# A change to a kernel

A Trainium2 kernel in raw Bass. Each change is traced through the code before it is run; then its result is given, and at the end why.

## The inputs

From the reference program:

~~~python
D_MODEL = 1024
BATCH = 1
SEQ = 256
DEPTH = 2
CTX_LEN = 256
GRID_W = 64
EPS = 1e-6
NA_HEADS = 8
NA_HEAD_DIM = 64
NA_WIDTH = NA_HEADS * NA_HEAD_DIM
NA_WIN_ROWS = 8
NA_WIN_COLS = 16
ROPE_THETA = 10000.0
ROT_HALF = NA_HEAD_DIM // 2
HG_HEADS = 4
HG_KEY_DIM = 128
HG_VAL_DIM = 128
HG_KEY_WIDTH = HG_HEADS * HG_KEY_DIM
HG_VAL_WIDTH = HG_HEADS * HG_VAL_DIM
HG_CHUNK = 64
GATE_FLOOR = 1e-30
IN_WIDTH = 3 * NA_WIDTH + 3 * HG_KEY_WIDTH + 2 * HG_VAL_WIDTH + 2 * D_MODEL
N_EXPERTS = 16
N_GROUPS = 4
EXPERTS_PER_GROUP = N_EXPERTS // N_GROUPS
TOP_K = 2
EXPERT_FF = 512
MASK_VALUE = -1e9
kernel_name = "hybrid_na_hgrn2_grouped_moe_dit"
_drawn_inputs = setup_inputs
def setup_inputs(seed: int = 0) -> dict:
    key = jax.random.key(seed)
    ks = jax.random.split(key, 24)
    D = D_MODEL
    def nrm(k, shape, scale):
        return jax.random.normal(k, shape, jnp.float32) * scale
    return {
        'x': nrm(ks[0], (BATCH, SEQ, D), 1.0),
        'c': nrm(ks[1], (BATCH, D), 1.0),
        'ctx': nrm(ks[2], (BATCH, CTX_LEN, D), 1.0),
        'c_ctx': nrm(ks[3], (D,), 1.0),
        'w_ada': nrm(ks[4], (DEPTH, D, 6 * D), 0.5 * D ** -0.5),
        'b_ada': nrm(ks[5], (DEPTH, 6 * D), 0.02),
        'norm1_g': 1.0 + nrm(ks[6], (DEPTH, D), 0.02),
        'w_in': nrm(ks[7], (DEPTH, D, IN_WIDTH), D ** -0.5),
        'na_rel_bias': nrm(ks[8], (DEPTH, NA_HEADS, 2 * NA_WIN_ROWS - 1, 2 * NA_WIN_COLS - 1), 0.1),
        'hg_lower_fwd': nrm(ks[9], (DEPTH, HG_KEY_WIDTH), 0.1),
        'hg_lower_bwd': nrm(ks[10], (DEPTH, HG_KEY_WIDTH), 0.1),
        'hg_norm_g': 1.0 + nrm(ks[11], (DEPTH, HG_VAL_DIM), 0.02),
        'w_na_o': nrm(ks[12], (DEPTH, NA_WIDTH, D), NA_WIDTH ** -0.5),
        'w_hg_o': nrm(ks[13], (DEPTH, HG_VAL_WIDTH, D), HG_VAL_WIDTH ** -0.5),
        'w_out': nrm(ks[14], (DEPTH, D, D), D ** -0.5),
        'norm2_g': 1.0 + nrm(ks[15], (DEPTH, D), 0.02),
        'w_router': nrm(ks[16], (D, N_EXPERTS), D ** -0.5),
        'router_bias': nrm(ks[17], (N_EXPERTS,), 0.01),
        'w_gate': nrm(ks[18], (DEPTH, N_EXPERTS, D, EXPERT_FF), D ** -0.5),
        'w_up': nrm(ks[19], (DEPTH, N_EXPERTS, D, EXPERT_FF), D ** -0.5),
        'w_down': nrm(ks[20], (DEPTH, N_EXPERTS, EXPERT_FF, D), EXPERT_FF ** -0.5),
        'final_g': 1.0 + nrm(ks[21], (D,), 0.02),
    }
def setup_inputs(seed=0):
    import zlib
    import numpy as np
    out = dict(_drawn_inputs(seed))
    spreads = {}
    factors = {'norm1_g': 3.862,
     'na_rel_bias': 6.673,
     'hg_lower_fwd': 5.843,
     'hg_lower_bwd': 8.0,
     'hg_norm_g': 4.19,
     'final_g': 7.61,
     'norm2_g': 3.032}
    for name, (base, spread) in spreads.items():
        noise = np.random.default_rng([zlib.crc32(name.encode()), seed]).standard_normal(out[name].shape)
        drawn = base * np.exp(spread * noise) if base else spread * noise
        out[name] = __import__('jax').numpy.asarray(drawn.astype(out[name].dtype))
    for name, factor in factors.items():
        out[name] = (out[name] * factor).astype(out[name].dtype)
    return out
~~~

## The kernel

This version passes the check below. Parts that the changes do not touch are left out, as marked.

~~~python
import itertools
import numpy as np
import concourse.bass as bass
from concourse import mybir
from contextlib import ExitStack
D = 1024
SEG = 256
TOK = 2 * SEG
DEPTH = 2
P = 128
KT = D // P
GRID_W = 64
# ... lines 13 to 17 left out
N_EXPERTS = 16
# ... lines 19 to 21 left out
SLOTS = 4
# ... lines 23 to 42 left out
C_IDENT, C_ONES, C_ROT, C_COS, C_SIN, C_WMUL, C_WNEG, C_IOTA, C_BEFORE = 0, 128, 256, 384, 640, 896, 960, 1024, 1152
C_N = 1280
def build(nc, A, out, stop=99):
    f32, f32r, u8, i32 = mybir.dt.float32, mybir.dt.float32r, mybir.dt.uint8, mybir.dt.int32
    ALU, ACT, AX = mybir.AluOpType, mybir.ActivationFunctionType, mybir.AxisListType
    V, S, G, T = nc.vector, nc.scalar, nc.gpsimd, nc.tensor
    at = [(nc.sbuf_base + 31) // 32 * 32]
# ... lines 50 to 69 left out
    pick2 = fixed("pick2", [P, 8])
    pick_expert = fixed("pick_expert", [P, N_EXPERTS])
# ... lines 72 to 87 left out
    epsv = fixed("epsv", [P, 1])
    unused_std = scraps[:, 2:3]
# ... lines 90 to 95 left out
    ident = const[:, C_IDENT:C_IDENT + P]
# ... lines 97 to 217 left out
    GATE, UP, DOWN = range(3)
    LANE = ((5, 1), (0, 3), (2, 4))
    LANES = SLOTS + 2
    slab_at = [ring_at + 16 * KB * i for i in range(SLOTS)] + [A0 + 92 * KB, A0 + 76 * KB]
    assert slab_at[4] + 16 * KB <= nc.sbuf_usable_end
    FIRST, AGAIN = (6, 7, 0, 1, 2, 3, 4, 5, 8), tuple(range(LANES))
    LATE_ORDER = [(0, GATE), (0, UP)]
    for e in range(1, N_EXPERTS):
# ... lines 226 to 231 stand in the diff
    gap_slab = [fixed(f"gap_slab{i}", [P, SLOT], offset=A0 + (24, 44, 60)[i] * KB) for i in range(3)]
    square_late = fixed("square_late", [P, 2 * KT, SEG], offset=A0)
# ... lines 234 to 238 left out
    which = fixed("which", [P, 4, 2, N_EXPERTS], offset=A0 + 28 * KB)
# ... lines 240 to 251 left out
    token_table = nc.dram_tensor("token_table", (TOK, D), f32, kind="Internal").ap()
    skew_table = nc.dram_tensor("skew_table", (DEPTH, P, NA_HEADS * 8 * GRID_W), f32, kind="Internal").ap()
    expert_table = nc.dram_tensor("expert_table", (N_EXPERTS * DEALT, D), f32, kind="Internal").ap()
    names = """const_loaded vec_loaded x_loaded tables_loaded bias_loaded out_stored psum_ready side_ready blanks_ready cond_ready
        pick2_ready ada_row ada_mod
# ... lines 257 to 264 left out
        group_picked group_weighted hidden_ready upper_kept group_spread rstd_ready gated cols_kept hidden_kept lower_kept hi_kept lo_kept first_half_spent first_halves_there sums_turned early_rows late_rows
# ... lines 266 to 272 left out
    with ExitStack() as ctx:
        sem = {n: ctx.enter_context(nc.semaphore(n)) for n in names}
        slot_full = [ctx.enter_context(nc.semaphore(f"slot_full{i}")) for i in range(len(FIRST))]
# ... lines 276 to 280 left out
        def slot_of(key):
            return loads.index(key)
# ... lines 283 to 286 left out
        for l in range(DEPTH):
# ... lines 288 to 300 left out
            for ph, n in ((2 * l, N_EXPERTS), (2 * l + 1, (OVER_ROUNDS, 3)[l] * N_EXPERTS)):
# ... lines 302 to 304 left out
                keys = [("moe", ph, e, k) for e, k in (LATE_ORDER if ph == 2 else [(e, k) for e in range(n) for k in range(3)])]
                loads += keys
                turn = (None, tuple(range(SLOTS)), FIRST, AGAIN)[ph]
# ... lines 308 to 310 left out
        def full(key):
            n = slot_of(key)
            return slot_full[lane[n]], 16 * lane[:n + 1].count(lane[n])
        def loads_before(ph):
            b = slot_of(("moe", ph, 0, 0))
            counts = [lane[:b].count(i) for i in range(len(FIRST))]
# ... lines 317 to 365 left out
        spent_by = ((("gate_done", 1), ("up_done", 1), ("y_done", 2)),
# ... lines 367 to 369 left out
        def total(ph, i, name, e, k):
            per = signals[name]
            static = sum(worth(p, name) for p in range(max(1, ph // 2 * 2), ph)) + 4 * per + per * e + k
            return sem[name], (static if i is None else i * (4 * per) + static)
# ... lines 374 to 383 left out
        def close_phase(engine, who, ph):
            for name in signalled_by[ph // 2][who]:
                engine.wait_ge(*total(ph, None, name, phases[ph][1] - 1, signals[name]))
# ... lines 387 to 484 left out
        def dealt(x, k, half=None):
            y = x.rearrange("p (k c) -> p k c", k=k)
            return y if half is None else y[:, :, half * P // 2:(half + 1) * P // 2]
        def in_turn(x, k):
            return x.rearrange("p (c k) -> p k c", k=k)
        def halves(x, h):
# ... lines 491 to 493 left out
        def _(pe):
            def open_bank(key, who, side=False, at=None):
                if side and at is not None:
# ... lines 497 to 499 left out
                elif at is not None:
# ... lines 501 to 513 left out
                if in_bank[b] is not None:
# ... lines 515 to 523 left out
            pe.wait_ge(sem["const_loaded"], 16)
            pe.wait_ge(sem["cond_ready"], 1)
            def ada_rows(n, at=None, side=False):
                g, slabs = ada_group(n)
                first, last = n == slabs[0], n == slabs[-1]
                key = ("ada", g)
                pe.wait_ge(*full(ada_loads[n]))
                w = ada_place(n).rearrange("p (k n) -> p k n", k=KT)
                if first:
                    open_bank(key, "ada_row", at=at, side=side)
                elif side:
                    sides[0] += 1
                    ready[key] = (ready[key][0], sides[0], "side_ready")
                else:
                    jobs[0] += 1
                    ready[key] = (ready[key][0], jobs[0], "psum_ready")
                o = bank[ready[key][0]]
                a = COND_AT - 2 * slabs.index(n)
                for k in range(KT):
                    r = 32 * (k % 4)
                    mm = T.matmul(o[r:r + 32, :], cond[:, k, a:a + 32], w[:, k, :], start=(first and k < 4),
                                  stop=(last and k >= 4))
                mm.then_inc(sem["side_ready" if side else "psum_ready"], 1)
                if n >= len(front_slab):
                    slot_spent[slot_of(ada_loads[n])] = (sem["psum_ready"], jobs[0])
            def ada_turn(n, at=None, side=False):
# ... lines 550 to 552 left out
                if g == 0:
                    pe.wait_ge(sem["pick2_ready"], 2)
                for j in range(4):
                    mm = T.matmul(o[:, 8 * j:8 * j + 8], adarow[:, g % 2, j * P:(j + 1) * P], pick2[:],
# ... lines 557 to 566 left out
            def spread_rstd(count, lo):
# ... lines 568 to 572 left out
                for t in range(lo // P, 4):
                    mm = T.matmul(o[:, t * P:(t + 1) * P], token_rstd[:, t:t + 1].to_broadcast([P, P]), ident, start=True, stop=True)
                mm.then_inc(sem["psum_ready"], 1)
            def tokens_by_halves(l, s, who, hi, lo, there=None):
                outs = [open_bank(("in", l, s, t), who) for t in range(4)]
                for k in range(KT):
                    key, _, w_low, w_high = near_row(l, s, k)
                    pe.wait_ge(sem["way_high"], way_no(l, s, k))
                    for x, name in ((hi, "tile_high"), (lo, "tile_low")):
                        if there is not None:
                            pe.wait_ge(sem[name], there + k + 1)
                        for t, o in enumerate(outs):
                            mm = T.matmul(o[:, :], x(k, t), w_high[:], start=(k == 0 and x is hi), stop=False)
# ... lines 586 to 592 left out
            def features_by_halves(l, s, who, hi, lo, there=None, first=0, beside=None):
# ... lines 594 to 596 left out
                for k in range(KT):
                    key, _, w_low, w_high = near_row(l, s, k)
                    pe.wait_ge(sem["way_high"], way_no(l, s, k))
                    for x, name in ((hi, "tile_high"), (lo, "tile_low")):
                        if there is not None:
                            pe.wait_ge(sem[name], there + k + 1)
                        for c, o in enumerate(outs):
                            mm = T.matmul(o[:, first:TOK], w_high[:, c * P:(c + 1) * P], x(k), start=(k == 0 and x is hi),
# ... lines 605 to 619 left out
            for l in range(DEPTH):
                if stop <= 10 * l + 1:
                    break
                lo = 0 if l == 0 else SEG
# ... lines 624 to 632 stand in the diff
                        if k == 0:
                            ada_rows(1, 2, side=True)
                            ada_rows(3, 2, side=True)
# ... lines 636 to 739 left out
                if l == 0:
                    ada_rows(4)
                    ada_rows(5)
# ... lines 743 to 884 left out
                def x_as_rows(half):
                    for t in range(2):
# ... lines 887 to 889 left out
                        for j in range(4):
                            mm = T.matmul(bank[b][:, j * P:(j + 1) * P], xT[:, 4 * half + j, SEG + t * P:SEG + (t + 1) * P],
                                          ident, start=(j == 0), stop=False)
# ... lines 893 to 895 left out
                if l == 1:
                    pe.wait_ge(sem["pick2_ready"], 4)
# ... lines 898 to 911 left out
                if l == 0:
                    pe.wait_ge(sem["pick2_ready"], 3)
# ... lines 914 to 1037 left out
                def join_tokens():
# ... lines 1039 to 1056 left out
                    def spread_segments():
# ... lines 1058 to 1060 left out
                        for sg in range(2):
                            pe.wait_ge(sem["rstd_found"], stds_before(2) + sg + 1)
                            for t in range(2 * sg, 2 * sg + 2):
                                mm = T.matmul(o[:, t * P:(t + 1) * P], token_rstd[:, t:t + 1].to_broadcast([P, P]), ident,
# ... lines 1065 to 1071 left out
                    for t in range(4):
# ... lines 1073 to 1077 left out
                        for d in range(KT):
                            c = d % 2 * SEG + t % 2 * P
                            mm = T.transpose(bank[t // 2 * 4 + d // 2][:, c:c + P], tok_rows[0][:, t, d * P:(d + 1) * P], ident)
# ... lines 1081 to 1084 left out
                def experts(ph):
# ... lines 1086 to 1093 left out
                    def turn_pick(i, e):
                        pe.wait_ge(*total(ph, i, "spread_ready", e - 1, 1))
                        for t in tiles:
                            mm = T.transpose(bank[4][:, t * P:(t + 1) * P], pickw[:, e % 2, t, :], ident)
                        mm.then_inc(sem["pickw_turned"], 1)
                    def turn_rows(i, e):
                        for half in range(2):
                            pe.wait_ge(*total(ph, i, "rows_ready", e, half + 1))
                            for j in range(4):
                                d = 4 * half + j
                                mm = T.transpose(bank[2 + half][:, j * P:(j + 1) * P], picked_rows[:, d * P:(d + 1) * P],
                                                 ident)
# ... lines 1106 to 1153 left out
                    def expert(i, e, last):
# ... lines 1155 to 1162 left out
                        for j in range(4):
                            mm = T.transpose(bank[5][:, j * P:(j + 1) * P], acts[:, j * P:(j + 1) * P], ident)
# ... lines 1165 to 1189 left out
                def narrow_experts(ph):
                    filled = loads_before(ph)
                    def weights(i, e, g):
                        m = LATE_ORDER.index((e, g)) if ph == 2 else 3 * e + g
                        turn = FIRST if ph == 2 else AGAIN
                        at = turn[m % len(turn)]
# ... lines 1196 to 1202 stand in the diff
                        for k in parts:
                            d = 2 * (e % 4) + k
# ... lines 1205 to 1209 left out
                    def turn_pairs(i, e):
                        pe.wait_ge(*total(ph, i, "group_weighted", e + 3, 1))
                        for pair in range(2):
                            for n, t in enumerate(tiles):
                                mm = T.transpose(bank[2][:, pair * SEG + n * P:pair * SEG + (n + 1) * P],
                                                 pickw4[:, t, pair * P:(pair + 1) * P], ident)
                        mm.then_inc(sem["pairs_turned"], 4)
                    def into_hidden(i, e, n):
                        pe.wait_ge(*total(ph, i, "cols_kept", e - e % 4 + 3, 1))
                        gate, up = weights(i, e, 0), weights(i, e, 1)
# ... lines 1220 to 1225 stand in the diff
                            if ph == 2 and e == 0 and k == KT // 2 - 1:
                                mm.then_inc(sem["first_half_spent"], 1)
                        mm.then_inc(sem["hidden_done"], 1)
                    def turn_hidden(i, e):
                        pe.wait_ge(*total(ph, i, "hidden_ready", e, 1))
                        pe.wait_ge(*total(ph, i, "hidden_kept", e - 1, 1))
                        if i is not None:
                            T.transpose(bank[1][:, 3 * P:4 * P], ident, ident)
                        for j in range(4):
                            mm = T.transpose(bank[1][:, j * 64:(j + 1) * 64], hidden[64:128, j * P:(j + 1) * P],
                                             ident[64:128, 64:128])
# ... lines 1237 to 1247 left out
                    def scatter(i, e, n, last=False, halves=(0, 1)):
                        pe.wait_ge(*total(ph, i, "group_spread", e - e % 4 + 3, 1))
                        for half in halves:
                            pe.wait_ge(*total(ph, i, "hi_kept", e, half + 1))
                            for t in range(2):
                                w = 512 // len(pair_hi[half])
                                for c, part in enumerate(pair_hi[half]):
                                    T.matmul(bank[4 + 2 * half + t][:, c * w:(c + 1) * w], spread4[:, n, e % 4 // 2, t * P:(t + 1) * P],
                                             part[:], start=False, stop=False)
# ... lines 1257 to 1265 left out
                        elif halves[-1] == 1:
                            mm.then_inc(sem["pairs_scattered"], 2)
                    open_phase(pe, "pe", ph)
                    if ph % 2 == 0:
# ... lines 1270 to 1274 left out
                        for e in range(N_EXPERTS):
# ... lines 1276 to 1284 left out
                            if e > 2:
                                p = e - 3 - (e - 3) % 2
                                scatter(None, p, p // 4 % 2, halves=((e - 3) % 2,))
# ... lines 1288 to 1293 left out
                        scatter(None, N_EXPERTS - 4, 1, halves=(1,))
# ... lines 1295 to 1312 left out
                else:
                    scatter = narrow_experts(2)
                pe.wait_ge(sem["crowd_ready"], l + 1)
                crowded = pe.value_load(crowd_int[0:1, 0:1])
                with pe.If(crowded > dealt_first[l]):
# ... lines 1318 to 1320 left out
                    else:
                        scatter(None, N_EXPERTS - 2, 1)
                        close_phase(pe, "pe", 2)
                        narrow_experts(3)
                        for n in range(4):
                            T.matmul(bank[4 + n][:, 0:64], ones[0:64, :], ident[0:64, 64:128], start=False, stop=True)\
                             .then_inc(sem["sums_done"], 1)
                with pe.Else():
                    if l == 1:
                        scatter(None, N_EXPERTS - 2, 1, last=True)
                        close_phase(pe, "pe", 2)
                    skip_phase(pe, "pe", 2 * l + 1)
                for ph in ((1,), (2, 3))[l]:
                    for m in range(3 * phases[ph][1]):
                        e, kind = LATE_ORDER[m] if ph == 2 else (m // 3, m % 3)
                        name, k = spent_by[l][kind]
                        slot_spent[slot_of(("moe", ph, 0, 0)) + m] = total(ph, None, name, e, k)
                if l == 0:
# ... lines 1339 to 1342 left out
                    continue
            if stop > 30:
                idle_products(bank[0][:, 0:SEG], 4)
                for b in range(4):
                    pe.wait_ge(sem["early_rows"], b // 2 + 1)
                    pe.wait_ge(sem["late_rows"], b // 2 + 1)
                    for k in range(2):
                        for t in range(2):
                            mm = T.transpose(bank[b][:, k * SEG + t * P:k * SEG + (t + 1) * P],
                                             y_rows[:, t, (2 * b + k) * P:(2 * b + k + 1) * P], ident)
                    mm.then_inc(sem["sums_turned"], 1)
        @block.sync
        def _(sp):
            sp.dma_start(vec[:], A["vec"]).then_inc(sem["vec_loaded"], 16)
            sp.dma_start(xT[:], A["xT"].rearrange("(k p) n -> p k n", p=P)).then_inc(sem["x_loaded"], 16)
            sp.dma_start(const[:], A["const"]).then_inc(sem["const_loaded"], 16)
# ... lines 1359 to 1366 left out
            def fill(n):
                src, k = source(loads[n])
                sp.dma_start(ring[:, lane[n], :].rearrange("p (k n) -> p k n", k=k), src)\
                    .then_inc(slot_full[lane[n]], 16)
            flat = [A[w].rearrange("l e (p k) n -> (l e) p k n", p=P) for w in ("w_gate", "w_up", "w_down")]
            by_pairs = A["w_down"].rearrange("l e (h p j) n -> (l e) p h j n", h=2, j=2)
            def fill_first(m, part=None):
                at, (e, kind) = FIRST[m % len(FIRST)], LATE_ORDER[m]
                k = (KT, KT, 4)[kind]
                ks = slice(0, k) if part is None else slice(part * k // 2, (part + 1) * k // 2)
                there = sem["first_halves_there"] if part == 0 else slot_full[at]
                sp.dma_start(narrow_slab[at][:].rearrange("p (k n) -> p k n", k=k)[:, ks, :], flat[kind][N_EXPERTS + e][:, ks, :])\
                    .then_inc(there, 16)
            def fill_front(n):
                sp.dma_start(front_slab[n][:].rearrange("p (k n) -> p k n", k=KT), source(ada_loads[n])[0])\
                    .then_inc(slot_full[FRONT_LANE + n], 16)
# ... lines 1383 to 1395 left out
            for l in range(DEPTH):
# ... lines 1397 to 1401 left out
                while n < gap_loads:
# ... lines 1403 to 1416 left out
                    if loads[n] == ("in", 1, 11):
                        sp.wait_ge(sem["og_ready"], 8)
                        for m in range(2):
                            fill_first(m)
# ... lines 1421 to 1425 left out
                def fill_expert(m, expert):
# ... lines 1427 to 1429 left out
                    sp.dma_start(to.rearrange("p (k n) -> p k n", k=k), src).then_inc(slot_full[s], 16)
                def fill_spent(ph, i, e, m):
                    name, k = spent_by[l][(m - (SLOTS, LANES)[l]) % 3]
                    sp.wait_ge(*total(ph, i, name, e + (m - (SLOTS, LANES)[l]) // 3, k))
                def fill_slab(e, kind):
                    to, (there, _) = expert_slab(e, kind)
                    if kind == DOWN:
                        sp.dma_start(to[:].rearrange("p (h j n) -> p h j n", h=2, j=2), by_pairs[e]).then_inc(there, 16)
                    else:
                        sp.dma_start(to[:].rearrange("p (k n) -> p k n", k=KT), flat[kind][e]).then_inc(there, 16)
# ... lines 1440 to 1446 left out
                if l == 0:
# ... lines 1448 to 1452 left out
                    for e, kind in ((0, GATE), (0, UP), (1, GATE), (0, DOWN), (1, UP), (1, DOWN)):
                        i = LANE[kind][e]
                        if (e, kind) == (0, DOWN):
                            fill_gap(10)
                        if (e, kind) == (1, UP):
# ... lines 1458 to 1465 left out
                        elif i == LANE[GATE][0]:
# ... lines 1467 to 1470 left out
                        fill_slab(e, kind)
                    def refill(e, kind, over, count):
                        if e + 2 < N_EXPERTS:
                            sp.wait_ge(sem[over], count)
                            fill_slab(e + 2, kind)
                    first_after = {lane[slot_of(("in", 1, s))]: slot_of(("in", 1, s)) for s in (3, 4, 5, 6)}
                    first_lane = lane[slot_of(("in", 1, 3))]
                    for e in range(-1, N_EXPERTS):
                        if e + 1 < N_EXPERTS:
                            refill(e + 1, GATE, "up_over", e + 2)
                            refill(e + 1, UP, "up_over", e + 2)
                        if e >= 0:
                            refill(e, DOWN, "down_over", 2 * e + 2)
# ... lines 1484 to 1490 left out
                    for i in range(SLOTS):
                        if i != first_lane:
                            sp.sem_inc(slot_full[i], 16)
                else:
                    for m in range(2, 3 * N_EXPERTS):
                        at = FIRST[m % len(FIRST)]
                        if m >= len(FIRST):
                            if m == AT_HALF[0]:
                                sp.wait_ge(sem["first_half_spent"], 1)
                                for early in AT_HALF:
                                    fill_first(early, 0)
                            e, kind = LATE_ORDER[m - len(FIRST)]
                            name, k = spent_by[l][kind]
# ... lines 1504 to 1508 left out
                        elif at == FIRST[-1]:
                            sp.wait_ge(sem["h_ready"], KT * 4)
# ... lines 1511 to 1516 stand in the diff
                with sp.If(crowded > dealt_first[l]):
                    if l == 0:
                        for i in range(SLOTS):
                            sp.wait_ge(slot_full[i], 16 * loads_before(1)[i])
# ... lines 1521 to 1532 left out
                with sp.Else():
                    for i in range((SLOTS, LANES)[l]):
                        sp.wait_ge(slot_full[i], 16 * loads_before(2 * l + 1)[i])
                        sp.sem_inc(slot_full[i], 16 * 3 * phases[2 * l + 1][1] // (SLOTS, LANES)[l])
                        if l == 0 and i == first_lane:
                            sp.sem_inc(slot_full[i], 16)
# ... lines 1539 to 1544 left out
            if stop <= 30:
                for i in range(LANES):
                    sp.wait_ge(slot_full[i], 16 * lane[:n].count(i))
# ... lines 1548 to 1556 left out
        def _(act):
# ... lines 1558 to 1570 left out
            def norm(key, count, lo, tail, ahead=None):
                act.wait_ge(sem["blanks_ready"], 2)
                S.activation(unused_std[:], epsv[:], ACT.Sqrt)
# ... lines 1574 to 1587 left out
            def finish_norm(key, count, lo):
# ... lines 1589 to 1591 left out
                S.activation(token_std[:, lo // P:4], result(key)[:, lo // P:4], ACT.Sqrt, scale=1.0 / D, bias=epsv[:, 0:1])\
# ... lines 1593 to 1606 left out
            def head_std(l, h, lo):
                act.wait_ge(*is_ready(("oms", l, h)))
                S.activation(std_of(l, h), result(("oms", l, h))[:, lo:TOK], ACT.Sqrt, scale=1.0 / P,
                             bias=epsv[:, 0:1]).then_inc(sem["hg_std"], 1)
# ... lines 1611 to 1613 left out
            for l in range(DEPTH):
# ... lines 1615 to 1947 left out
                def join_tokens():
                    for t in range(4):
                        if t == 3:
                            S.activation(unused_std[:], epsv[:], ACT.Sqrt)
# ... lines 1952 to 1962 left out
                def segment_std(sg):
# ... lines 1964 to 1966 left out
                    S.activation(token_std[:, 2 * sg:2 * sg + 2], result(key)[:, 0:2], ACT.Sqrt, scale=1.0 / D,
                                 bias=epsv[:, 0:1]).then_inc(sem["norm_std"], 1)
                def experts(ph):
                    filled = loads_before(ph)[0]
                    def split_high(i, e, g):
                        m = 3 * e + g
                        s = m % SLOTS
                        full_at = 16 * (filled + m // SLOTS + 1)
                        act.wait_ge(slot_full[s], full_at if i is None else i * 48 + full_at)
# ... lines 1976 to 2024 left out
                def narrow_experts(ph):
                    def keep_cols(i, e, n, b):
                        act.wait_ge(*total(ph, i, "cols_gathered", e, 1))
                        act.wait_ge(*total(ph, i, "hidden_done", e - e % 4 - (5 if i is None else 1), 1))
                        S.activation(picked[:, n, 2 * (e % 4):2 * (e % 4) + 2, :].rearrange("p k c -> p (k c)"),
                                     bank[b][:, :], ACT.Copy).then_inc(sem["cols_kept"], 1)
                    def keep_gated(i, e):
                        act.wait_ge(*total(ph, i, "hidden_done", e, 1))
                        act.wait_ge(*total(ph, i, "hidden_ready", e - 1, 1))
                        S.activation(gated[64:128, :], bank[0][0:64, :], ACT.Silu).then_inc(sem["gated"], 1)
                    def keep_high(i, e, n):
                        act.wait_ge(*total(ph, i, "group_spread", e - e % 4 + 3, 1))
                        act.wait_ge(*total(ph, i, "pairs_scattered", e - 1, 1))
                        for half in range(2):
                            act.wait_ge(*total(ph, i, ("lower_kept", "upper_kept")[half], e + 1, 1))
                            w = 512 // len(pair_hi[half])
                            for c, part in enumerate(pair_hi[half]):
                                a = slice(half * 512 + c * w, half * 512 + (c + 1) * w)
                                op = S.activation(part[:], y_pair[:, (e // 2) % 2, a], ACT.Copy,
                                                  scale=pair_weight[:, n, e % 4 // 2:e % 4 // 2 + 1])
                            op.then_inc(sem["hi_kept"], 1)
# ... lines 2046 to 2050 left out
                    if ph % 2 == 0:
# ... lines 2052 to 2055 left out
                        for e in range(N_EXPERTS):
                            keep_gated(None, e)
                            if e + 4 < N_EXPERTS:
                                keep_cols(None, e + 4, (e // 4 + 1) % 2, 2)
                            keep_hidden(None, e)
                            if e and e % 2 == 0:
                                keep_high(None, e - 2, (e - 2) // 4 % 2)
                        return
                    with act.Fori(0, phases[ph][1] // 4) as i:
                        for c in range(4):
                            keep_cols(i, c, 0, 2)
                        for e in range(4):
                            keep_gated(i, e)
                            keep_hidden(i, e)
                            if e % 2 == 1:
                                keep_high(i, e - 1, 0)
                if l == 0:
                    dealt_experts()
                else:
                    narrow_experts(2)
                    close_phase(act, "act", 2)
                act.wait_ge(sem["crowd_ready"], l + 1)
                crowded = act.value_load(crowd_int[0:1, 0:1])
                with act.If(crowded > dealt_first[l]):
                    if l == 0:
                        act.wait_ge(sem["rows_back"], 16)
                        S.activation(hrow_hi[:], hrow_back[:], ACT.Copy).then_inc(sem["back_hi"], 1)
                        experts(1)
                    else:
                        narrow_experts(3)
                with act.Else():
                    skip_phase(act, "act", 2 * l + 1)
                if l == 0:
                    join_tokens()
            if stop > 30:
                S.activation(unused_std[:], epsv[:], ACT.Sqrt)
                for n in range(4):
                    act.wait_ge(sem["sums_done"], n + 1)
                    S.activation(y_rows[:, n % 2, n // 2 * 512:(n // 2 + 1) * 512], bank[4 + n][:, :], ACT.Square, accum_out=row_squares[:, n:n + 1])\
                        .then_inc(sem["square_ready"], 1)
                act.wait_ge(sem["square_added"], sums_before(4) + 1)
                S.activation(row_stds, row_sums, ACT.Sqrt, scale=1.0 / D, bias=epsv[:, 0:1]).then_inc(sem["norm_std"], 1)
# ... lines 2098 to 2109 left out
        def _(pool):
            for l in range(DEPTH):
# ... lines 2112 to 2114 left out
                def decays(hp, unit, u):
# ... lines 2116 to 2122 left out
                    stays, moves = halves(x[:, 0, 0:na, :], h), halves(x[:, 1, 0:na, :], h)
                    for way, (p, off) in enumerate(((pf, 1), (pb, 0))):
                        left, right = halves(p[:, r, off:off + SEG], h)
# ... lines 2126 to 2137 left out
                if l:
                    continue
# ... lines 2140 to 2169 left out
        def _(dve):
# ... lines 2171 to 2176 left out
            V.memset(epsv[:], EPS).then_inc(sem["blanks_ready"], 1)
            V.memset(chosen_and_blank[:, 4, :], 0.0).then_inc(sem["blanks_ready"], 1)
            V.memset(first_index[:], 0).then_inc(sem["blanks_ready"], 1)
            V.memset(router[:, :, N_EXPERTS:32], 0.0).then_inc(sem["pick2_ready"], 1)
# ... lines 2181 to 2188 left out
            V.tensor_tensor(lowtmp[:, 4], lowtmp[:, 1], lowtmp[:, 3], ALU.mult)
            link(V.tensor_tensor(lowtmp[:, 5], lowtmp[:, 2], lowtmp[:, 3], ALU.mult))
            V.tensor_tensor(lower[:, :, 0], lowtmp[:, 4], lowtmp[:, 4], ALU.subtract)
# ... lines 2192 to 2201 stand in the diff
                every = slice(slabs[0], slabs[-1] + 1, step)
                dve.wait_ge(*is_ready(("adaT", g)))
# ... lines 2204 to 2217 left out
            def add_square(count, k, lo):
                if k == 0:
                    return
                dve.wait_ge(sem["square_ready"], squares_before(count) + k + 1)
                if k > 1:
                    dve.wait_ge(sem["square_added"], sums_before(count) + k - 1)
                V.tensor_tensor(square_sum[:, lo:TOK], square[:, 0, lo:TOK] if k == 1 else square_sum[:, lo:TOK],
                                square[:, k % 2, lo:TOK], ALU.add).then_inc(sem["square_added"], 1)
            def invert(count, lo):
                dve.wait_ge(sem["norm_std"], stds_before(count) + 1)
                V.reciprocal(token_rstd[:, lo // P:4], token_std[:, lo // P:4]).then_inc(sem["rstd_found"], 1)
            def norm(count, lo, behind=None):
                dve.wait_ge(*is_ready(("rstd", count)))
                rstd = result(("rstd", count))
                for k in range(KT):
# ... lines 2233 to 2237 left out
                     .then_inc(sem["normed_ready"], 1)
                    if count == 0 and k == 5:
# ... lines 2240 to 2253 stand in the diff
                    a = slice(sg * SEG, (sg + 1) * SEG)
                    op = V.scalar_tensor_tensor(xT[:, d, a], key_bank[:, a], mod[:, l, at_gate + d, 1 - sg:2 - sg],
                                                xT[:, d, a], ALU.mult, ALU.add)
                return op
            for l in range(DEPTH):
# ... lines 2259 to 2336 left out
                def factors(hp, unit, u, d):
# ... lines 2338 to 2346 left out
                    if unit - 1 <= LEVELS:
# ... lines 2348 to 2355 left out
                        else:
                            for way, to in enumerate(halves(stays, h)):
                                V.tensor_tensor(to, to, halves((kf, kb)[way][:, r, :], h)[way], ALU.mult)
# ... lines 2359 to 2373 left out
                def collect(hp, unit, u):
                    lev = unit - 1
                    for h in range(2):
                        if lev > LEVELS:
# ... lines 2378 to 2380 left out
                            continue
# ... lines 2382 to 2555 left out
                if l:
                    op.then_inc(sem["pick2_ready"], 1)
# ... lines 2558 to 2788 left out
                def narrow_experts(ph):
# ... lines 2790 to 2813 left out
                    def weigh_slots(n):
                        V.tensor_scalar(spread4[:, n].rearrange("p a c -> p (a c)"), bank[2][:, :], 0.0, None, ALU.not_equal)
                        V.tensor_reduce(pair_weight[:, n, :], bank[2][:, :].rearrange("p (a c) -> p a c", a=2), AX.X, ALU.add)\
                         .then_inc(sem["group_spread"], 4)
                    def keep_high(i, e, n, half):
                        dve.wait_ge(*total(ph, i, ("lower_kept", "upper_kept")[half], e + 1, 1))
                        w = 512 // len(pair_hi[half])
                        for c, part in enumerate(pair_hi[half]):
                            a = slice(half * 512 + c * w, half * 512 + (c + 1) * w)
                            op = V.tensor_scalar(part[:], y_pair[:, (e // 2) % 2, a], pair_weight[:, n, e % 4 // 2:e % 4 // 2 + 1],
                                                 None, ALU.mult)
                        op.then_inc(sem["hi_kept"], 1)
                    def keep_low(i, e, n, halves=(0, 1)):
                        for half in halves:
                            dve.wait_ge(*total(ph, i, "hi_kept", e, half + 1))
                            w = 512 // len(pair_hi[half])
                            for c, part in enumerate(pair_hi[half]):
                                a = slice(half * 512 + c * w, half * 512 + (c + 1) * w)
                                op = V.scalar_tensor_tensor(pair_lo[:, (e // 2) % 2, a], y_pair[:, (e // 2) % 2, a],
                                                            pair_weight[:, n, e % 4 // 2:e % 4 // 2 + 1], part[:].bitcast(f32),
                                                            ALU.mult, ALU.subtract)
                            op.then_inc(sem["lo_kept"], 1)
                    def keep_spread(i, e, n):
                        dve.wait_ge(*total(ph, i, "pairs_turned", e + 3, 1))
                        dve.wait_ge(*total(ph, i, "pairs_scattered", e - (5 if i is None else 1), 1))
# ... lines 2839 to 2843 left out
                    def keep_y(i, e, halves=(0, 1)):
# ... lines 2845 to 2847 left out
                        if 0 in halves:
                            V.tensor_tensor(y_pair[r:r + 64, (e // 2) % 2, 0:512], bank[3][0:64, :], gain_rows[0:64, 0:512],
                                            ALU.mult).then_inc(sem["lower_kept"], 1)
                        if 1 in halves:
# ... lines 2852 to 2854 left out
                    if ph % 2 == 0:
# ... lines 2856 to 2869 left out
                                keep_low(None, e - 2, (e - 2) // 4 % 2)
                        dve.wait_ge(*total(ph, None, "pairs_scattered", N_EXPERTS - 3, 1))
                        keep_y(None, N_EXPERTS - 1, (0,))
                        keep_high(None, N_EXPERTS - 2, 1, 0)
                        keep_y(None, N_EXPERTS - 1, (1,))
                        keep_low(None, N_EXPERTS - 2, 1, (0,))
                        keep_high(None, N_EXPERTS - 2, 1, 1)
                        keep_low(None, N_EXPERTS - 2, 1, (1,))
                        return
                    with dve.Fori(0, phases[ph][1] // 4) as i:
                        pick_group(i, 0, False)
                        keep_spread(i, 0, 0)
                        for e in range(4):
# ... lines 2883 to 2888 left out
                else:
                    narrow_experts(2)
                    close_phase(dve, "dve", 2)
                crowded = dve.value_load(crowd_int[0:1, 0:1])
                with dve.If(crowded > dealt_first[l]):
# ... lines 2894 to 2907 left out
                    else:
                        narrow_experts(3)
# ... lines 2910 to 2959 left out
def kernel(**inputs):
# ... lines 2961 to 2987 left out
    aps = {n: nc.dram_tensor(f"in_{n}", x.shape, _mybir.dt.from_np(x.dtype), kind="ExternalInput").ap()
           for n, x in arrays.items()}
    out = nc.dram_tensor("out_yT", (D, SEG), _mybir.dt.float32, kind="ExternalOutput").ap()
# ... lines 2991 to 2993 left out
~~~

## The check

Each version is built for the chip and then run in the instruction-level simulator with its race detector on. The run must end, and the outputs must be finite and agree with the reference within bounds. A version can fail by a data race, a semaphore race, a deadlock, NaN or inf, wrong values, a read of memory that it has not written, or a refusal by the build. The simulator fills memory that was never written with NaN and refuses most reads of bytes that still belong to an earlier tile.

## Change 1, to the kernel above

~~~diff
--- before.py
+++ after.py
@@ -226,6 +226,7 @@
         LATE_ORDER += [(e, GATE), (e, UP), (e - 1, DOWN)]
     LATE_ORDER += [(N_EXPERTS - 1, DOWN)]
     AT_HALF = (len(FIRST), len(FIRST) + 1)
+    HALVED = (N_EXPERTS - 2, N_EXPERTS - 1)
     narrow_at = slab_at[:SLOTS] + [B0, hT_at, A0 + 16 * KB, B0 + 16 * KB, xT_at]
     narrow_slab = [fixed(f"narrow_slab{i}", [P, SLOT], offset=narrow_at[i]) for i in range(len(FIRST))]
     slab = [fixed(f"slab{i}", [P, SLOT], offset=slab_at[i]) for i in range(LANES)]
@@ -624,9 +625,9 @@
                 segs = segs_of[l]
                 if l == 0:
                     mean_square(("ms", l, 0), 0, 0)
+                    ada_rows(0, 2)
                     spread_rstd(0, 0)
-                    for n in (0, 2):
-                        ada_rows(n, 2)
+                    ada_rows(2, 2)
                     ada_turn(2, 3)
                     turns[0] += 2
                     def later_front(k):
@@ -1196,7 +1197,10 @@
                         full_at = 16 * (filled[at] + m // len(turn) + 1)
                         if ph == 2 and m in AT_HALF:
                             pe.wait_ge(sem["first_halves_there"], 32)
-                        pe.wait_ge(slot_full[at], full_at if i is None else i * 32 + full_at)
+                        if ph == 2 and e in HALVED and g != DOWN:
+                            pe.wait_ge(sem["first_halves_there"], 32 * (HALVED.index(e) + 2))
+                        else:
+                            pe.wait_ge(slot_full[at], full_at if i is None else i * 32 + full_at)
                         return narrow_slab[at][:].rearrange("p (k n) -> p k n", k=(KT, KT, 4)[g])
                     def gather_cols(i, e, b, parts=(0, 1)):
                         pe.wait_ge(*total(ph, i, "group_picked", e - e % 4 + 3, 1))
@@ -1220,6 +1224,11 @@
                         pe.wait_ge(*total(ph, i, "hidden_ready", e - 1, 1))
                         pe.wait_ge(*total(ph, i, "gated", e - 1, 1))
                         for k in range(KT):
+                            if ph == 2 and e in HALVED and k == KT // 2:
+                                for g in (GATE, UP):
+                                    m = LATE_ORDER.index((e, g))
+                                    at = FIRST[m % len(FIRST)]
+                                    pe.wait_ge(slot_full[at], 16 * (filled[at] + m // len(FIRST) + 1))
                             x = picked[:, n, k, (e % 4) * 64:(e % 4 + 1) * 64]
                             T.matmul(bank[0][0:64, :], x, gate[:, k, :], start=(k == 0), stop=(k == KT - 1))
                             mm = T.matmul(bank[0][64:128, :], x, up[:, k, :], start=(k == 0), stop=(k == KT - 1))
@@ -1511,6 +1520,17 @@
                             sp.wait_ge(*is_ready(("x_rows", 0)))
                         else:
                             sp.wait_ge(*is_ready(("rows", 1, 3, 1)))
+                        late, part = LATE_ORDER[m]
+                        if late in HALVED and part == GATE:
+                            continue
+                        if late in HALVED and part == UP:
+                            e, kind = LATE_ORDER[m - 1 - len(FIRST)]
+                            name, k = spent_by[l][kind]
+                            sp.wait_ge(*total(2, None, name, e, k))
+                            for half in range(2):
+                                fill_first(m - 1, half)
+                                fill_first(m, half)
+                            continue
                         fill_first(m, 1 if m in AT_HALF else None)
                 sp.wait_ge(sem["crowd_ready"], l + 1)
                 crowded = sp.value_load(crowd_int[0:1, 0:1])
@@ -2192,10 +2212,6 @@
             link(V.tensor_tensor(lowtmp[:, 6], lowtmp[:, 4], lowtmp[:, 5], ALU.add))
             link(V.tensor_tensor(lower[:, :, 1], lowtmp[:, 6], lowtmp[:, 4], ALU.subtract))
             link(V.tensor_scalar(upper[:], lower[:], -1.0, 1.0, ALU.mult, ALU.add))
-            dve.wait_ge(sem["const_loaded"], 16)
-            by_row = ident.rearrange("p (j c) -> p c j", c=32)
-            V.tensor_reduce(pick2[:], by_row[:, 0:8, :], AX.X, ALU.add).then_inc(sem["pick2_ready"], 1)
-            V.tensor_reduce(pick_expert[:], by_row[:, 0:N_EXPERTS, :], AX.X, ALU.add).then_inc(sem["pick2_ready"], 1)
             def ada_mod(n):
                 g, slabs = ada_group(n)
                 size, step = len(slabs), slabs[1] - slabs[0]
@@ -2240,14 +2256,17 @@
                         ada_mod(3)
                     if behind and k:
                         behind(k - 1)
+            for k in range(KT):
+                add_square(0, k, 0)
+            invert(0, 0)
             dve.wait_ge(sem["const_loaded"], 16)
+            by_row = ident.rearrange("p (j c) -> p c j", c=32)
+            V.tensor_reduce(pick2[:], by_row[:, 0:8, :], AX.X, ALU.add).then_inc(sem["pick2_ready"], 1)
+            V.tensor_reduce(pick_expert[:], by_row[:, 0:N_EXPERTS, :], AX.X, ALU.add).then_inc(sem["pick2_ready"], 1)
             link(V.tensor_tensor(numbered[:], ident, iota, ALU.mult))
             link(V.tensor_reduce(tokid[:, 0:1], numbered[:], AX.X, ALU.add))
             for t in range(1, 4):
                 V.tensor_scalar(tokid[:, t:t + 1], tokid[:, 0:1], float(t * P), None, ALU.add)
-            for k in range(KT):
-                add_square(0, k, 0)
-            invert(0, 0)
             ada_mod(2)
             def add_scaled(key_bank, l, d, at_gate, lo):
                 for sg in range(1 if lo else 0, 2):
~~~

### Trace

1. The diff, in order.
   - A constant `HALVED = (14, 15)`.
   - Layer 0 PE order: `ada_rows(0, 2)` now precedes `spread_rstd(0, 0)`, and `ada_rows(2, 2)` follows it. This touches bank 2, the rstd bank and `psum_ready`.
   - PE `weights`: gate and up of experts 14 and 15 wait on `first_halves_there` at 64 and 96 instead of on `slot_full`.
   - PE `into_hidden`: the `slot_full` waits of both slabs come at k == 4.
   - SP: gate and up slabs of 14 and 15 are filled in halves, with the gate load deferred to the up trip.
   - DVE: the `pick2` and `pick_expert` reductions, with their `const_loaded` wait, move behind `invert(0, 0)`.
   - DVE: `add_square` and `invert` move ahead of the `numbered`/`tokid` work.

2. Indices. `LATE_ORDER` starts (0,G), (0,U), then adds (e,G), (e,U), (e-1,D). So (e,G) is at 3e-1, (e,U) at 3e and (e-1,D) at 3e+1. Expert 14 gate is m=41 and up is m=42; expert 15 gate is 44 and up is 45; (13,D) is 43. With `FIRST = (6,7,0,1,2,3,4,5,8)`, m=41 takes FIRST[5]=3, 42 takes FIRST[6]=4, 44 takes FIRST[8]=8 and 45 takes FIRST[0]=6. `AT_HALF` is (9, 10), that is (3,U) and (2,D), disjoint from the halved ones.

3. PE order in layer 0. Does the `psum_ready` numbering survive? `ada_rows(0)` opens key ("ada", 0), `spread_rstd` takes the next job, and `ada_rows(2)` executes `jobs[0] += 1` and sets `ready[key]` to that number. A reader of the ada rows waits for the later job, so both slabs are in. Accumulation: the slab 0 matmuls use start only for k < 4, one per 32-row strip, and slab 2 uses start=False. A spread matmul with start=True elsewhere clears only its own bank's bits. Whether the spread takes another bank than 2 rests on `open_bank` lines left out, which no printed line contradicts. `ada_rows(0)` waits for its weight DMA and `cond_ready`, neither of which needs `rstd_found`. No cycle shows.

4. DVE move. Who writes `pick2` before its first read? PE has `pe.wait_ge(sem["pick2_ready"], 2)` for g == 0. The increments stay in the same order: the router memset gives 1, pick2 gives 2 and pick_expert gives 3. The waits at 2, 3 and 4 keep their meaning. Can the added delay lock? DVE's `add_square` needs ACT's squares, and `invert` needs `norm_std`, which depends on the mean square that PE issues first, ahead of the turn. PE's turn waits on DVE only after the spread, and the spread itself needs `invert`. `ada_mod(2)` needs the turn and still comes after the reductions. The const wait now stands just before the first read of `ident`. This closes.

5. SP loop, trips 41 to 45.
   - m=41: m-9=32 is (11,G). SP waits for its spent signal, then `continue`.
   - m=42: m-9=33 is (11,U), waited; the new lines also wait for `LATE_ORDER[32]` = (11,G). The fills are (41,0), (42,0), (41,1), (42,1).
   - m=43: m-9=34 is (10,D), then a whole fill.
   - m=44: (12,G) waited, then `continue`.
   - m=45: (12,U) and (12,G) waited, then (44,0), (45,0), (44,1), (45,1).

   Overwriting: lane 3 was last used by m=32, lane 4 by 33, lane 8 by 35 and lane 6 by 36, and each is waited for. No write-after-read fault here. The half ranges 0..4 and 4..8 cover KT=8.

6. Counts. In `fill_first`, part 0 increments `first_halves_there` by 16 and part 1 increments `slot_full[at]` by 16. So each halved load still gives its lane 16, and `full_at` is unchanged for later loads and for the phase end. `first_halves_there` receives 32 from AT_HALF, 64 after (41,0) and (42,0), and 96 after (44,0) and (45,0). PE waits 32*(0+2)=64 for e=14 and 96 for e=15. The totals fit and no wait is unreachable. At k == 4, `slot_full` orders the upper halves ahead of their reads.

7. Is every increment that can reach 64 one of the first four DMAs' increments? The four new first halves share one semaphore. The wait for 64 must mean that (41,0) and (42,0) have fully landed. By the Trainium skill's DMA page, each engine posts its own +1, DMAs from one issuing engine do not complete in FIFO order, and two DMAs in flight on one semaphore can let a wait pass before the earlier one has landed. So (44,0) must not be issued before PE has passed 64.

8. Testing that. SP issues (44,0) after the spent signals of (12,G) and (12,U). These signals concern expert 12; the exact names in `spent_by[1]` are left out. Expert 12's work needs the weights of expert 12, m=35 and m=36, not m=41 or 42. PE performs `into_hidden(12)`, then 13, and only then `weights` of 14, with the wait for 64. Thus SP can issue (44,0) and (45,0) while (41,0) and (42,0) are still in flight. SP itself never waits for `first_halves_there` or for `slot_full` of lanes 3 and 4 in between. Trip 43 waits only for (10,D).

9. By numbers: after AT_HALF the value is 32. Suppose (41,0) has given 15, (42,0) 16 and (44,0) 1. The value is 64 and PE begins reading lane 3's first half, of which one engine's share may be absent. Does a later PE wait cover it? The `slot_full` waits stand at k == 4, after the k = 0..3 matmuls have read the first halves. `hidden_ready` and `gated` at 13 concern DVE and ACT output. Nothing closes it.

10. Is the older 32 wait sound by comparison? AT_HALF's pair is waited for jointly at 32, in expert 3's and expert 2's turns. The next increments come only after expert 11 is spent, which follows PE's passing of 32. So the old use was safe. The wait for 96 is also safe, since it needs all six increments.

11. Operands and space. The half DMAs use the same slab views as AT_HALF did, no new buffer appears and no legality question arises.

12. Weighing. The layer 0 reorder and the DVE move close as far as the printed lines show. The counts reach their targets, so no hang is expected. The wait for 64 can be met by increments from expert 15's first halves, because their issue is gated on expert 12 rather than on the wait itself. That is an ambiguous wait first of all; the stale read of lanes 3 or 4 is its consequence. The forecast is a semaphore race on `first_halves_there`.

Verdict before the run: it fails with a semaphore race (chance of passing: 14 in 100).

### Result

The version failed with a semaphore race.

~~~text
SemaphoreRace: PE (I-8979) waits for semaphore $199 first_halves_there >= 64, which can be met by SP (I-10266) (incremented it to 48), SP (I-10267) (incremented it to 64) and also by SP (I-10275) (incremented it to 80), SP (I-10276) (incremented it to 96): on hardware the wait may pass after either.
~~~

## Trying a fix

Step 9 found this, with steps 7 and 8. The PE wait I-8979 for `first_halves_there` >= 64 is expert 14's; I-10266 and I-10267 (48, 64) are loads 41 and 42, while I-10275 and I-10276 (80, 96) are loads 44 and 45, issued without waiting for that pair.

~~~diff
--- before.py
+++ after.py
@@ -1528,4 +1528,5 @@
                             name, k = spent_by[l][kind]
                             sp.wait_ge(*total(2, None, name, e, k))
+                            sp.wait_ge(sem["first_halves_there"], 32 * (HALVED.index(late) + 1))
                             for half in range(2):
                                 fill_first(m - 1, half)
~~~

SP now waits for 64 before it issues loads 44 and 45, so their increments come after all those that the PE wait counts. Before loads 41 and 42 it waits for 32, which the `AT_HALF` pair supplies. Only issued DMAs feed these waits, so no cycle arises, and every count is unchanged. The remaining risk is a fault hidden behind this one, in the layer 0 reorder or in the spent waits on left-out lines; it looks small. Chance of passing: 88 in 100.

The patched version passed the check.

The pass confirms that ordering the second pair behind the first removes the race; the patched version was not run on a chip. The patch cures the fault and keeps both halved experts. It gives up the overlap of expert 15's pair with expert 14's first halves. Its wait for 32 before expert 14's pair looks redundant, since by step 10 expert 11's spent signals already imply it; their names in `spent_by[1]` are left out. A second semaphore for expert 15's pair would also serve.

## Why change 1 failed

The deciding rule is in the message and in the Trainium skill's DMA page: DMAs in flight together on one semaphore can let a wait pass before the earlier one has landed. Before the change only `AT_HALF`'s pair counted on `first_halves_there`, so 32 was its final value, and the slabs of experts 14 and 15 counted on their lanes' `slot_full`.

A chip could be harmed too: PE reads the first halves at k = 0..3, before the `slot_full` waits at `k == KT // 2`, so stale weights could enter expert 14's products (not run).

The trace in hindsight. The forecast was right. Steps 8 and 9 decided it, and they hold, as does step 7's question. The last sentence of step 7 is too strict: (44,0) may also be issued before PE has passed 64, if the increments that the wait counts have all arrived, which is what the patch arranges. The message confirms the values that follow from step 6. Step 3 rested on the left-out `open_bank` lines. Step 5's spent waits, and step 8's for expert 12, lie in left-out lines or use left-out `spent_by[1]` names. The patched version passed with the reordered `ada_rows` and the moved `pick2` reductions in it, which agrees with steps 3 and 4, although no run tested those hunks alone.

To carry over. When a change sends further DMAs to a semaphore that already counts earlier ones, check that the later DMAs are issued only after the consumer has passed its wait for the earlier ones, or after the earlier ones have fully landed; otherwise the intermediate count does not say which data landed.
